# A change to a kernel

A Trainium2 kernel in Tile. Each change is traced through the code before it is run; then its result is given, and at the end why.

## The inputs

From the reference program:

~~~python
D_MODEL = 2048
BATCH = 1
SEQ = 256
DEPTH = 1
N_META = 16
CHUNK = 128
N_BRANCH = 4
BRANCH_W = D_MODEL // 4
EPS = 1e-6
LRU_BLOCKS = 8
LRU_BLOCK_DIM = BRANCH_W // LRU_BLOCKS
LRU_CONV = 4
LRU_PAD = (2, 1)
LRU_C = 8.0
HY_CONV = 3
HY_PAD = (1, 1)
HY_BANDS = 16
HY_EMB = 1 + 2 * HY_BANDS
HY_FFN = 64
HY_SIN_FREQ = 1.0
HY_DECAY_MIN = 3.07
HY_DECAY_MAX = 15.35
HY_FILTER_SCALE = 0.004
RET_HEADS = 4
RET_DK = BRANCH_W // RET_HEADS
RET_DV = BRANCH_W // RET_HEADS
ROPE_BASE = 10000.0
HG_HEADS = 4
HG_EXPAND = BRANCH_W // HG_HEADS
D_FF = -(-8 * D_MODEL // (3 * 256)) * 256
GATE_COLS = N_BRANCH * D_MODEL
MIX_COLS = 14 * BRANCH_W
N_IN_COLS = MIX_COLS + GATE_COLS
F32 = jnp.float32
kernel_name = "hybrid_rglru_hyena_retention_hgrn2_encoder"
~~~

The reference program's inputs, by name, type and shape:

~~~text
x: float32 [1, 256, 2048]
meta: float32 [16, 2048]
norm_mix: float32 [1, 2048]
norm_ffn: float32 [1, 2048]
w_in: float32 [1, 2048, 15360]
lru_conv_w: float32 [1, 4, 512]
lru_conv_b: float32 [1, 512]
lru_wa: float32 [1, 2, 8, 64, 64]
lru_ba: float32 [1, 2, 512]
lru_wx: float32 [1, 2, 8, 64, 64]
lru_bx: float32 [1, 2, 512]
lru_lambda: float32 [1, 2, 512]
hy_conv_w: float32 [1, 3, 1536]
hy_conv_b: float32 [1, 1536]
hy_w1: float32 [1, 33, 64]
hy_b1: float32 [1, 64]
hy_w2: float32 [1, 64, 64]
hy_b2: float32 [1, 64]
hy_w3: float32 [1, 64, 1024]
hy_decay: float32 [1, 1024]
hy_bias: float32 [1, 512]
hgrn_lb_logits: float32 [1, 512]
w_branch_out: float32 [1, 4, 512, 2048]
w_out: float32 [1, 2048, 2048]
ffn_w_gate: float32 [1, 2048, 5632]
ffn_w_up: float32 [1, 2048, 5632]
ffn_w_down: float32 [1, 5632, 2048]
norm_final: float32 [2048]
~~~

## The kernel

This version passes the check below. Parts that the changes do not touch are left out, as marked.

~~~python
import math
from contextlib import ExitStack
import numpy as np
import concourse.bass as bass
import concourse.tile as tile
from concourse import mybir
from concourse.masks import make_identity
F32 = mybir.dt.float32
F32R = mybir.dt.float32r
U8 = mybir.dt.uint8
AF = mybir.ActivationFunctionType
ALU = mybir.AluOpType
PSUM = bass.MemoryType.PSUM
P = 128
D = 2048
SEQ = 256
META = 16
T = SEQ + META
LEAD = 48
W = 512
NW = 4
KT = D // P
EPS = 1e-6
NFREQ = 512
MIX = 14 * W
LEVELS = (64, 32, 16, 8, 4, 2, 1)
GU_HALF = (6, 5)
NS, NH, NT = 7, 6, 8
NPOOL = 2
NWARM = 40
WPAD = 64
WAHEAD = 250
MAGIC = 12582912.0
TWO_PI_1 = 6.28125
TWO_PI_2 = float(np.float32(2 * math.pi - TWO_PI_1))
BORDER = (1, 3, 2, 0)
C_AX, C_AG, C_BU, C_CQ, C_CK, C_CV, C_CG, C_DQ, C_DFF, C_DFB, C_DI, C_DG = 0, 1, 2, 5, 6, 7, 8, 9, 10, 11, 12, 13
def mix_chunks():
    pairs = lambda *cs: [((c, w), (c, w + 1)) for c in cs for w in (0, 2)]
    heads = lambda hp: [((c, 2 * hp), (c, 2 * hp + 1)) for c in (C_DFF, C_DFB, C_DQ, C_DI, C_DG)]
    return {"A": pairs(C_AX, C_AG), "B": [((C_BU + 1, w), (C_BU + 2, w)) for w in range(NW)] + pairs(C_BU),
            "C": pairs(C_CQ, C_CK, C_CV, C_CG), "D": heads(0), "E": heads(1)}
SCHED = "BBBBBCDDDDCBCDECEECCGEECCAGAAGAG"
PCOL = {}
_n = 0
for _name, _w in (("norm_mix", 16), ("ind", P), ("norm_ffn", 16), ("lcw", 16), ("lcb", 4), ("lba", 8), ("lbx", 8), ("lam", 8),
                  ("hcw", 36), ("hcb", 12), ("hbias", 4), ("lb", 4), ("b1", 1), ("b2", 1), ("dec", 8),
                  ("negt", 2), ("nyq", 1), ("fill", 48)):
    PCOL[_name] = _n
    _n += _w
NPAR = _n
def body(tc, a, out):
    nc = tc.nc
    V, G, A, PE = nc.vector, nc.gpsimd, nc.scalar, nc.tensor
    MUL, ADD, SUB = ALU.mult, ALU.add, ALU.subtract
    st = ExitStack()
    pool = lambda name, bufs=1, **k: st.enter_context(tc.tile_pool(name=name, bufs=bufs, **k))
# ... lines 58 to 63 left out
    def ps(name="ps", shape=(P, 512)):
        return psp.tile(list(shape), F32, tag="ps", name=name)
    par = const.tile([P, NPAR], F32, name="par")
    nc.sync.dma_start(par[:, :PCOL["norm_ffn"]], a["par"][:, :PCOL["norm_ffn"]])
    def pc(name, i=0, rows=P):
        return par[:rows, PCOL[name] + i:PCOL[name] + i + 1]
    ident = const.tile([P, P], F32, name="ident")
    make_identity(nc, ident)
    last = {}
    behind = {}
    def after(ins, prev):
        tc.add_manual_dep(ins.ins, prev.ins.name, mybir.DependencyInfo(
            mybir.DependencyClass.NoSync, mybir.DependencyReason.DATA), reason="order at the head")
    wpos = [0]
    first = []
    def piece(kt, cols, dst=None, skip=0):
        i = wpos[0]
        wpos[0] += 1
        with tc.high_priority(offset=WAHEAD if i >= 6 else 0):
            raw = rawp.tile([P, kt, cols], F32, tag="raw", name="raw")
            nc.sync.dma_start(raw, a["w"][i].rearrange("p (k n) -> p k n", k=kt))
            if dst:
                hi, lo = dst
            else:
                hi, lo = [p.tile([P, 1024 + WPAD], F32R, tag=x, name=x)[:, skip:skip + 1024]
                          .rearrange("p (k n) -> p k n", k=kt) for p, x in ((hip, "hi"), (lop, "lo"))]
            if i < NPOOL:
                for j in range(kt):
                    ins = G.tensor_scalar(hi[:, j], raw[:, j], 1.0, 0.0, op0=MUL, op1=ADD)
                    if "G" in last:
                        after(ins, last["G"])
                    ins = G.tensor_tensor(lo[:, j], raw[:, j], hi[:, j].bitcast(F32), op=SUB)
                    last["G"] = ins
            else:
                ins = A.copy(hi, raw)
                if i in behind:
                    after(ins, behind[i][0])
                ins = V.tensor_tensor(lo, raw, hi.bitcast(F32), op=SUB)
                if i in behind:
                    after(ins, behind[i][1])
            if i == 1:
                first.append(ins.ins)
        return hi, lo
    later = []
    def xs_gemm(xh, xl, kts, at=2):
        acc = [accp.tile([P, 512], F32, tag="acc", name=f"acc{t}") for t in range(2)]
# ... lines 110 to 124 left out
    def lut(*args, new=False, **kw):
        ins = A.activation(*args, **kw)
        if new or not group:
            group.append([])
            del group[:-2]
        group[-1].append(ins.ins)
        if len(group) > 1:
            for prev in group[-2]:
                tc.add_manual_dep(ins.ins, prev.name, mybir.DependencyInfo(
                    mybir.DependencyClass.NoSync, mybir.DependencyReason.DATA), reason="table order")
        return ins
    def split(hi, lo, src):
        A.copy(hi, src)
        V.tensor_sub(lo, src, hi.bitcast(F32))
    def rsqrt(dst, ssum, scale):
        V.tensor_scalar(dst, ssum, scale, EPS, op0=MUL, op1=ADD)
        A.activation(dst, dst, AF.Sqrt)
        V.reciprocal(dst, dst)
    np_ = pool("n")
    nh, nl = [np_.tile([P, KT, LEAD + T], F32R, tag=x, name=x)[:, :, LEAD:] for x in ("nh", "nl")]
    gp = pool("g", 12)
    def half(name):
        return gp.tile([P, 512], F32, tag="half", name=name)
    ph1 = ExitStack()
    zp = ph1.enter_context(tc.tile_pool(name="z", bufs=1))
    mx = ExitStack()
    poolm = lambda name, bufs=1, **k: mx.enter_context(tc.tile_pool(name=name, bufs=bufs, **k))
    mc = poolm("mc")
    mp = poolm("mp")
    def S(name, *dims, rows=P, dt=F32):
        return mp.tile([rows, *dims], dt, tag="S", name=name, bufs=NS)
    def H(name, *dims, rows=P, dt=F32):
        if math.prod(dims) <= 512:
            return gp.tile([rows, *dims], dt, tag="half", name=name)
        return mp.tile([rows, *dims], dt, tag="H", name=name, bufs=NH)
    def TT(name, *dims, rows=P, dt=F32):
        return mp.tile([rows, *dims], dt, tag="T", name=name, bufs=NT)
    def tiny(name, *dims, rows=P, dt=F32):
        return mp.tile([rows, *dims], dt, tag="tiny", name=name, bufs=8)
    mlp = H("mlp", 128 + T, rows=64)
    f2 = mc.tile([P, T], F32, name="f2")
    def sine(dst, src, bias):
        x = TT("sx", T, rows=64)
        k = TT("sk", T, rows=64)
        V.tensor_scalar(x, src, bias, None, op0=ADD)
        V.tensor_scalar(k, x, 1.0 / (2 * math.pi), MAGIC, op0=MUL, op1=ADD)
        V.tensor_scalar(k, k, -MAGIC, None, op0=ADD)
        for c in (TWO_PI_1, TWO_PI_2):
            V.scalar_tensor_tensor(x, k, -c, x, op0=MUL, op1=ADD)
        V.tensor_scalar(x, x, 3.1415925, -3.1415925, op0=ALU.min, op1=ALU.max)
        A.activation(dst, x, AF.Sin)
    def sines():
        G.dma_start(mlp, a["mlp"])
        p1 = ps("pf1")
        PE.matmul(p1[:64, :T], mlp[:33, 0:64], mlp[:33, 128:], start=True, stop=True)
        f1 = TT("f1", T, rows=64)
        sine(f1, p1[:64, :T], pc("b1", rows=64))
        p2 = ps("pf2")
        PE.matmul(p2[:64, :T], mlp[:, 64:128], f1, start=True, stop=True)
        sine(f2[:64], p2[:64, :T], pc("b2", rows=64))
        G.memset(f2[64:], 0.0)
    warm = tiny("warm", 1)
    V.memset(warm, 1.0)
    A.activation(warm, warm, AF.Sqrt)
    xm = TT("xm", 256)
    nc.sync.dma_start(xm, a["meta"].rearrange("t (p c) -> (t p) c", p=8))
    xts = []
    for t in range(2):
        halves = [zp.tile([P, 1024], F32, tag=f"z{2 * t + i}", name=f"x{t}_{i}") for i in range(2)]
        for i in range(2):
            nc.sync.dma_start(halves[i], a["x"][t * P:t * P + P, i * 1024:i * 1024 + 1024])
        xts.append(halves)
    nc.sync.dma_start(par[:, PCOL["norm_ffn"]:], a["par"][:, PCOL["norm_ffn"]:])
    ss = tiny("ss", 3, 4)
    rs = tiny("rs", 3)
    def quarter(g, q):
        return xts[g][q // 2][:, q % 2 * 512:q % 2 * 512 + 512]
    dump = H("dump", 256)
    A.activation(dump, xm, AF.Square, accum_out=ss[:, 2, 0:1])
# ... lines 204 to 232 left out
    def rescale(q):
        for t in range(2):
            x, r = quarter(t, q), rs[:, t:t + 1]
            if t == 0:
                ins = A.activation(x, x, AF.Copy, scale=r)
            else:
                ins = V.tensor_scalar(x, x, r, None, op0=MUL)
            after(ins, last["AV"[t]])
            last["AV"[t]] = ins
# ... lines 242 to 256 left out
    def late(eng, ins):
        tc.add_manual_dep(ins.ins, anchor[eng].ins.name, mybir.DependencyInfo(
            mybir.DependencyClass.NoSync, mybir.DependencyReason.DATA), reason="after the norm")
    zl = [zp.tile([P, NW, SEQ], F32R, tag=f"z{b}", name=f"zl{b}") for b in range(4)]
    zh = [zp.tile([P, NW, SEQ], F32R, tag=f"z{4 + b}", name=f"zh{b}") for b in range(4)]
    lbw = mc.tile([P, 2, NW], F32, name="lbw")
    sp = mc.tile([P, 2, 8], F32, name="sp")
    adec = mc.tile([P, 8], F32, name="adec")
    masks = mc.tile([P, len(LEVELS), P], U8, name="masks")
    lower = mc.tile([P, 4, P], F32, name="lower")
    late(1, V.memset(lower, 1.0))
    V.memset(lower[:, :, 0:1], 0.0)
    def mix_chunk(t0):
        acc = [accp.tile([P, T], F32, tag="acc", name=f"mix{c}") for c in range(2)]
        for q in range(4):
            wh, wl = piece(4, 256, skip=16 if t0 else 0)
            for j in range(4):
                k = 4 * q + j
                for c in range(2):
                    s = slice(c * P, c * P + P)
                    o = acc[c][:, t0:T]
                    PE.matmul(o, wh[:, j, s], nh[:, k, t0:T], start=(k == 0), stop=False)
                    PE.matmul(o, wh[:, j, s], nl[:, k, t0:T], start=False, stop=False)
                    PE.matmul(o, wl[:, j, s], nh[:, k, t0:T], start=False, stop=(k == KT - 1))
        return acc
    def put_z(b, w, n, z):
        split(zh[b][:, w:w + n], zl[b][:, w:w + n], z)
    def conv3(dst, src, ct, t0):
        n = T - t0
        w = lambda k: pc("hcw", 3 * ct + k)
        A.activation(dst, src[:, t0:T], AF.Identity, scale=w(1), bias=pc("hcb", ct))
        d0 = 0 if t0 else 1
        V.scalar_tensor_tensor(dst[:, d0:], src[:, t0 + d0 - 1:T - 1], w(0), dst[:, d0:], op0=MUL, op1=ADD)
        V.scalar_tensor_tensor(dst[:, :n - 1], src[:, t0 + 1:T], w(2), dst[:, :n - 1], op0=MUL, op1=ADD)
    spec = [mc.tile([P, 2, W], F32, name=f"spec{f}") for f in range(2)]
    wrap = mc.tile([P, NW, 31], F32, name="wrap")
    fwd = [x.rearrange("p (t a) b -> p t (a b)", t=2) for x in (zh[2], zl[2])]
    def mm3(o, w, x, start, stop):
        for i, (a_, b_) in enumerate(((0, 0), (0, 1), (1, 0))):
            PE.matmul(o, w[a_], x[b_], start=start and i == 0, stop=stop and i == 2)
    def filters():
        sines()
        late(0, A.activation(adec, par[:, PCOL["dec"]:PCOL["dec"] + 8], AF.Abs))
        w3 = S("w3", 1024)
        G.dma_start(w3, a["hy_w3"])
        dec = S("dec", 1024)
        G.dma_start(dec, a["hy_decay"].partition_broadcast(P))
        A.activation(dec, dec, AF.Abs)
        fwd_t = S("fwd_t", 2, NFREQ)
        G.dma_start(fwd_t, a["dft"])
        split(fwd[0], fwd[1], fwd_t)
        hs = [H(f"hs{t}", W) for t in range(2)]
        hd = [H(f"hd{t}", W) for t in range(2)]
        hb = [H(f"hb{t}", W) for t in range(2)]
        for t in range(2):
            e = S("fe", 1024)
            A.activation(e, dec, AF.Exp, scale=pc("negt", t))
            for hf in range(2):
                pf = ps("pf3")
                PE.matmul(pf, f2[:, t * P:t * P + P], w3[:, hf * 512:hf * 512 + 512], start=True, stop=True)
                dst = e[:, 0:512] if hf == 0 else hb[t]
                V.tensor_tensor(dst, pf, e[:, hf * 512:hf * 512 + 512], op=MUL)
            if t == 0:
                V.memset(hb[0][0:1, :], 0.0)
            V.tensor_tensor(hs[t], e[:, 0:512], hb[t], op=ADD)
            V.tensor_tensor(hd[t], e[:, 0:512], hb[t], op=SUB)
        for s in range(4):
            pk = ps("pk")
            if s % 2 == 0:
                src = []
                for x in hs if s == 0 else hd:
                    src.append((H("hh", W, dt=F32R), H("hl", W, dt=F32R)))
                    split(*src[-1], x)
            for t in range(2):
                mm3(pk, [f[:, t, s * P:s * P + P] for f in fwd], src[t], t == 0, t == 1)
                if s == 2 and t == 0:
                    for j in range(2):
                        PE.matmul(pk[0:1, :], pc("nyq"), hb[j], start=False, stop=False)
            A.copy(spec[s % 2][:, s // 2], pk)
        tail = tiny("trow", 31)
        G.dma_start(tail, a["trow"].partition_broadcast(P))
        pw = ps("pw")
        for c in range(8):
            PE.matmul(pw[:, c * 31:c * 31 + 31], w3[:, c * P:c * P + P], f2[:, T - 31:T], start=True, stop=True)
        ew = TT("ew", 8, 31)
        V.tensor_tensor(ew, adec[:, :, None].to_broadcast([P, 8, 31]), tail[:, None, :].to_broadcast([P, 8, 31]), op=MUL)
        A.activation(ew, ew, AF.Exp, scale=-1.0)
        V.tensor_tensor(ew, ew, pw[:, 0:248].rearrange("p (c l) -> p c l", c=8), op=MUL)
        V.memset(wrap, 0.0)
        V.tensor_copy(wrap[:, :, 15:31], ew[:, 0:4, 15:31])
        V.tensor_tensor(wrap[:, :, 16:31], wrap[:, :, 16:31], ew[:, 4:8, 14::-1], op=SUB)
    def mixer_b():
        u = S("u", NW, T)
        for w in range(NW):
            if w == 3:
                with tc.issue_after(first[0]):
                    filters()
            acc = yield 0
            x1 = TT("x1", T)
            conv3(x1, acc[0], NW + w, 0)
            vv = TT("vv", T)
            conv3(vv, acc[1], 2 * NW + w, 0)
            V.tensor_tensor(u[:, w], x1, vv, op=MUL)
        x0 = S("x0", NW, SEQ)
        for wp in range(2):
            acc = yield META - 2
            for c in range(2):
                conv3(x0[:, 2 * wp + c], acc[c], 2 * wp + c, META)
        inv_t = S("inv_t", 4, SEQ)
        G.dma_start(inv_t, a["idft"])
        inv = zh[0], zl[0]
        split(*inv, inv_t)
        fwd_m = H("fwd_m", NFREQ)
        G.dma_start(fwd_m, a["dftm"])
        fwdm = H("fwdm", NFREQ, dt=F32R)
        A.copy(fwdm, fwd_m)
        V.tensor_sub(fwdm[64:96], fwd_m[64:96], fwdm[64:96].bitcast(F32))
# ... lines 374 to 377 left out
        for t in range(3):
            pu = ps("pu")
            for w in range(NW):
                src = u[:, w, META + t * P:META + t * P + P] if t < 2 else um[:, w]
                PE.transpose(pu[:, w * P:w * P + P], src, ident)
            if t < 2:
                split(ut[0][:, t], ut[1][:, t], pu)
            else:
                A.copy(utm, pu)
                V.tensor_sub(utm[32:64], pu[32:64], utm[32:64].bitcast(F32))
        ys = []
        for f in range(2):
            pr = []
            for s in (f, f + 2):
                pu = ps("pd")
                for t in range(2):
                    mm3(pu, [f[:, t, s * P:s * P + P] for f in fwd], [x[:, t] for x in ut], t == 0, False)
                PE.matmul(pu, fwdm[:, s * P:s * P + P], utm, start=False, stop=True)
                pr.append(pu)
            y = [H(f"y{f}{i}", W) for i in range(2)]
            yp = [S(f"y{f}{x}", 2, W, dt=F32R) for x in "hl"]
# ... lines 399 to 407 left out
            if f == 0:
                G.tensor_copy(y[0][0:1], rr[0:1])
                G.tensor_copy(y[1][0:1], ii[0:1])
            for i in range(2):
                split(yp[0][:, i], yp[1][:, i], y[i])
            ys.append(yp)
        prod = S("prod", NW, META, META)
        win = bass.AP(tensor=wrap.tensor, offset=wrap.offset, ap=[list(wrap.ap[0]), [31, NW], [1, META], [1, META]])
        V.tensor_tensor(prod, win, u[:, :, META - 1::-1][:, :, None, :].to_broadcast([P, NW, META, META]), op=MUL)
        ycor = tiny("ycor", NW, META)
        V.tensor_reduce(ycor, prod, op=ADD, axis=mybir.AxisListType.X)
        for wp in range(2):
            z = H("zb", 2, SEQ)
            py = ps("py")
            for c in range(2):
                w = 2 * wp + c
                for s in range(4):
                    mm3(py[:, c * SEQ:c * SEQ + SEQ], [y[:, s // 2, w * P:w * P + P] for y in ys[s % 2]],
                        [x[:, s] for x in inv], s == 0, s == 3)
            for c in range(2):
                w = 2 * wp + c
                V.scalar_tensor_tensor(z[:, c], u[:, w, META:], pc("hbias", w), py[:, c * SEQ:c * SEQ + SEQ],
                                       op0=MUL, op1=ADD)
            wsl = slice(2 * wp, 2 * wp + 2)
            V.tensor_tensor(z[:, :, SEQ - META:], z[:, :, SEQ - META:], ycor[:, wsl], op=ADD)
            V.tensor_tensor(z, z, x0[:, wsl], op=MUL)
            put_z(1, 2 * wp, 2, z)
        yield
    def head_out(b, pos, gate, group, h0=0):
        n = len(pos)
        on = [H(f"on{i}", 4, P) for i in range(n)]
        rs = tiny("rsh", 4 * n)
        if group:
            mv = tiny("mv", 4 * n, 2)
            for i in range(4 * n):
                bs = tiny("bs", 6)
                V.bn_stats(bs, pos[i // 4][:, i % 4 * P:i % 4 * P + P])
                V.bn_aggr(mv[:, i], bs)
            rsqrt(rs, mv[:, :, 1], 1.0)
        else:
            ss = tiny("ssh", 4 * n)
            for i in range(4 * n):
                A.activation(on[i // 4][:, i % 4], pos[i // 4][:, i % 4 * P:i % 4 * P + P], AF.Square,
                             accum_out=ss[:, i:i + 1])
            rsqrt(rs, ss, 1.0 / P)
        for m in range(n):
            for j in range(4):
                i = 4 * m + j
                src = pos[m][:, j * P:j * P + P]
                if group:
                    V.tensor_scalar(on[m][:, j], src, mv[:, i, 0:1], rs[:, i:i + 1], op0=SUB, op1=MUL)
                else:
                    V.tensor_scalar(on[m][:, j], src, rs[:, i:i + 1], None, op0=MUL)
            pt = ps("pt")
            for j in range(4):
                PE.transpose(pt[:, j * P:j * P + P], on[m][:, j], ident)
            z = H("zz", 2, SEQ)
            V.tensor_tensor(z, pt.rearrange("p (h t) -> p h t", h=2), gate[:, 2 * m:2 * m + 2], op=MUL)
            put_z(b, h0 + 2 * m, 2, z)
    def silu(dst, src):
        n = dst.shape[-1]
        sg = TT("sg", n)
        A.activation(sg, src, AF.Sigmoid)
        V.tensor_tensor(dst, src, sg, op=MUL)
    ready = []
    def mixer_d(hp):
        if not ready:
            ready.append(True)
            with tc.issue_after(first[0]):
                logit = par[:, PCOL["lb"]:PCOL["lb"] + NW]
                late(1, V.tensor_tensor(lbw[:, 0], logit, logit, op=SUB))
                A.activation(lbw[:, 0], lbw[:, 0], AF.Exp)
                V.reciprocal(lbw[:, 1], lbw[:, 0])
# ... lines 481 to 487 left out
        acc = yield 0
# ... lines 489 to 492 left out
        fb = H("fb", 2, SEQ)
        acc = yield META
        for c in range(2):
            h = 2 * hp + c
            A.activation(fb[:, c], acc[c][:, META:], AF.Sigmoid)
            V.tensor_scalar(fb[:, c], fb[:, c], lbw[:, 1, h:h + 1], lbw[:, 0, h:h + 1], op0=MUL, op1=ADD)
        q = H("q", 2, SEQ)
        acc = yield META
        for c in range(2):
            silu(q[:, c], acc[c][:, META:])
        vi = H("vi", 2, T)
        acc = yield 0
        for c in range(2):
            A.copy(vi[:, c], acc[c])
        gt = H("gt", 2, SEQ)
        acc = yield META
        for c in range(2):
            silu(gt[:, c], acc[c][:, META:])
        bs = H("bs", 4, P)
        A.activation(bs.rearrange("p (h c) t -> p h (c t)", h=2), ff[:, :, META:], AF.Ln)
        bm = tiny("bm", 2, META)
        A.activation(bm, ff[:, :, 0:META], AF.Ln)
# ... lines 515 to 528 left out
        kb = H("kb", 2, SEQ)
        V.tensor_scalar(kb, fb, -1.0, 1.0, op0=MUL, op1=ADD)
        kfs = kf[:, :, META:]
        vt = H("vt", 2, 2 * P)
        vtm = H("vtm", 2 * P)
        pv = ps("pv")
        for c in range(2):
# ... lines 536 to 548 left out
        for i in range(4):
            s = slice(i * P, i * P + P)
            PE.matmul(psd[:, s], ksf[:, s], qf[:, s], start=True, stop=True)
        A.copy(sc.rearrange("p c n -> p (c n)"), psd)
        for li, m in enumerate(LEVELS):
            nb = 512 // (2 * m)
            ex = S("ex", 2, 512)
            blk = lambda t: t.rearrange("p (n t) -> p n t", t=2 * m)
# ... lines 557 to 572 left out
            for i in range(4):
                s = slice(i * P, i * P + P)
                PE.matmul(pl[:, s], qk[:, 1, s], qk[:, 0, s], start=True, stop=True)
            V.copy_predicated(sc, masks[:, li][:, None, :].to_broadcast([P, 4, P]),
                              pl.rearrange("p (c n) -> p c n", c=4))
        hc = lambda t, c: t.rearrange("p (h c) t -> p h c t", h=2)[:, :, c]
        cx = [TT(f"cx{i}", 2, P) for i in range(5)]
        V.tensor_tensor(ptot, ptot, hc(pe, 0)[:, :, P - 1:P], op=ADD)
        V.tensor_tensor(cx[0], ptot.to_broadcast([P, 2, P]), hc(pe, 0), op=SUB)
# ... lines 582 to 597 left out
        V.tensor_tensor(km[:, 1], km[:, 0], btot.to_broadcast([P, 2, META]), op=ADD)
        A.activation(km, km, AF.Exp)
        V.tensor_tensor(km, km, kf[:, :, 0:META][:, None].to_broadcast([P, 2, 2, META]), op=MUL)
        sx = H("sx_", 4, P)
        px = ps("px")
        pm = ps("pm")
        for c in range(2):
            PE.matmul(px[:, (2 * c) * P:(2 * c + 1) * P], cx[4][:, c], cx[0][:, c], start=True, stop=True)
            PE.matmul(px[:, (2 * c + 1) * P:(2 * c + 2) * P], cx[3][:, c], cx[2][:, c], start=True, stop=True)
            PE.matmul(pm[:, (2 * c) * P:(2 * c + 1) * P], kmp[:, 0, c], cx[1][:, c], start=True, stop=True)
            PE.matmul(pm[:, (2 * c + 1) * P:(2 * c + 2) * P], kmp[:, 1, c], cx[2][:, c], start=True, stop=True)
        A.copy(sx.rearrange("p c n -> p (c n)"), px)
        sm = H("sm", 4, P)
        A.copy(sm.rearrange("p c n -> p (c n)"), pm)
        po = ps("po")
        for c in range(2):
            for t in range(2):
                i = 2 * c + t
                o = po[:, i * P:i * P + P]
                PE.matmul(o, sc[:, i], vt[:, t, c * P:c * P + P], start=True, stop=False)
                PE.matmul(o, sx[:, i], vt[:, 1 - t, c * P:c * P + P], start=False, stop=False)
                PE.matmul(o, sm[:, i], vtm[:, c * P:c * P + P], start=False, stop=True)
        head_out(3, [po], gt, False, 2 * hp)
        yield
    def mixer_c():
        rope = H("rope", 2, T)
        with tc.issue_after(first[0]):
            G.dma_start(rope, a["rope"])
        def rotate(x, n):
            y = S("rot", NW, n)
            G.dma_start(y[0:64], x[64:128])
            G.dma_start(y[64:128], x[0:64])
            cs = rope[:, 0, T - n:][:, None, :].to_broadcast([P, NW, n])
            sn = rope[:, 1, T - n:][:, None, :].to_broadcast([P, NW, n])
            V.tensor_tensor(x, x, cs, op=MUL)
            V.tensor_tensor(y, y, sn, op=MUL)
            V.tensor_tensor(x, x, y, op=ADD)
        cq = S("cq", NW, SEQ)
        for hp in range(2):
            acc = yield META
            for c in range(2):
                A.copy(cq[:, 2 * hp + c], acc[c][:, META:])
        rotate(cq, SEQ)
        ck = S("ck", NW, T)
        for hp in range(2):
            acc = yield 0
            for c in range(2):
                A.copy(ck[:, 2 * hp + c], acc[c])
        rotate(ck, T)
        cv = S("cv", NW, T)
        for hp in range(2):
            acc = yield 0
            for c in range(2):
                A.copy(cv[:, 2 * hp + c], acc[c])
        vt = S("cvt", 2, W)
        vtm = H("cvtm", W)
        for t0, dst in ((META, vt[:, 0]), (META + P, vt[:, 1]), (0, vtm)):
            pv = ps("pv")
            for h in range(NW):
                PE.transpose(pv[:, h * P:h * P + P], cv[:, h, t0:t0 + P], ident)
            A.copy(dst, pv)
        cg = S("cg", NW, SEQ)
        for hp in range(2):
            acc = yield META
            for c in range(2):
                silu(cg[:, 2 * hp + c], acc[c][:, META:])
        pos = []
        for hp in range(2):
            po = ps("poc")
            for c in range(2):
                h = 2 * hp + c
                dm = H("dm", 2, SEQ)
                G.dma_start(dm, a["decay"][:, h])
                dmm = TT("dmm", SEQ)
                G.dma_start(dmm, a["decaym"][:, h])
                pc_ = ps("psc")
                for t in range(2):
                    PE.matmul(pc_[:, t * SEQ:t * SEQ + SEQ], ck[:, h, META + t * P:META + t * P + P], cq[:, h],
                              start=True, stop=True)
                pcm = ps("pscm")
                PE.matmul(pcm[:, 0:SEQ], ck[:, h, 0:P], cq[:, h], start=True, stop=True)
                V.tensor_tensor(dm, pc_.rearrange("p (t n) -> p t n", t=2), dm, op=MUL)
                V.tensor_tensor(dmm, pcm[:, 0:SEQ], dmm, op=MUL)
                for t in range(2):
                    o = po[:, (2 * c + t) * P:(2 * c + t + 1) * P]
                    i = slice(t * P, t * P + P)
                    v_ = slice(h * P, h * P + P)
                    PE.matmul(o, dm[:, 0, i], vt[:, 0, v_], start=True, stop=False)
                    PE.matmul(o, dm[:, 1, i], vt[:, 1, v_], start=False, stop=False)
                    PE.matmul(o, dmm[:, i], vtm[:, v_], start=False, stop=True)
            pos.append(po)
        head_out(2, pos, cg, True)
        yield
    def mixer_a():
        with tc.issue_after(first[0]):
            lam = par[:, PCOL["lam"]:PCOL["lam"] + 8]
            s1, s2, s3 = tiny("s1", 8), tiny("s2", 8), tiny("s3", 8)
            late(0, A.activation(s1, lam, AF.Abs))
            A.activation(s1, s1, AF.Exp, scale=-1.0)
            V.tensor_scalar(s2, s1, 2.0, None, op0=ADD)
# ... lines 698 to 704 left out
            V.tensor_tensor(s3, s3, s1, op=MUL)
            late(1, V.tensor_scalar(s2, lam, -1.0, 0.0, op0=MUL, op1=ALU.max))
            V.scalar_tensor_tensor(s3, s3, 2.0, s2, op0=MUL, op1=ADD)
            V.tensor_scalar(sp[:, 0], s3, 8.0, None, op0=MUL)
# ... lines 709 to 712 left out
        xc = S("xc", NW, T)
        for wp in range(2):
            acc = yield 0
            for c in range(2):
                w = 2 * wp + c
                tap_ = lambda k: pc("lcw", 4 * w + k)
                o = xc[:, w]
                A.activation(o, acc[c], AF.Identity, scale=tap_(2), bias=pc("lcb", w))
                V.scalar_tensor_tensor(o[:, 2:], acc[c][:, :T - 2], tap_(0), o[:, 2:], op0=MUL, op1=ADD)
                V.scalar_tensor_tensor(o[:, 1:], acc[c][:, :T - 1], tap_(1), o[:, 1:], op0=MUL, op1=ADD)
                V.scalar_tensor_tensor(o[:, :T - 1], acc[c][:, 1:], tap_(3), o[:, :T - 1], op0=MUL, op1=ADD)
        rr, gg = [], []
        for d in range(2):
            t0 = META * d
            n = T - t0
            r = S(f"r{d}", NW, n)
            g = S(f"gi{d}", NW, n)
            for w in range(NW):
                for j, (dst, bias) in enumerate(((r, "lba"), (g, "lbx"))):
                    pg = ps("pg")
                    PE.matmul(pg[:, :n], lruw[d][:, 2 * w + j], xc[:, w, t0:], start=True, stop=True)
                    lut(dst[:, w], pg[:, :n], AF.Sigmoid, bias=pc(bias, NW * d + w), new=(d == w == j == 0))
            V.tensor_tensor(g, g, xc[:, :, t0:], op=MUL)
            rr.append(r)
            gg.append(g)
        aas = []
        for d in range(2):
            r, n = rr[d], T - META * d
            aa = S(f"aa{d}", NW, n)
            aas.append(aa)
            for w in range(NW):
                i = NW * d + w
                lut(aa[:, w], r[:, w], AF.Exp, scale=sp[:, 1, i:i + 1], new=(d == w == 0))
                lut(r[:, w], r[:, w], AF.Tanh, scale=sp[:, 0, i:i + 1])
            for w in range(NW):
                sq = TT("sq", n)
                V.tensor_tensor(sq, aa[:, w], aa[:, w], op=MUL)
                V.scalar_tensor_tensor(r[:, w], sq, 1.0, r[:, w], op0=ADD, op1=MUL)
        for d in range(2):
            lut(rr[d], rr[d], AF.Sqrt, new=(d == 0))
        for d in range(2):
            g, aa = gg[d], aas[d]
            V.tensor_tensor(g, g, rr[d], op=MUL)
            for w in range(NW):
                o = (slice(None), w, slice(None, None, -1 if d else 1))
                V.tensor_tensor_scan(g[o], aa[o], g[o], 0.0, op0=MUL, op1=ADD)
        hsum = gg[1]
        V.tensor_tensor(hsum, hsum, gg[0][:, :, META:], op=ADD)
        for wp in range(2):
            acc = yield META
            z = H("za", 2, SEQ)
            for c in range(2):
                lut(z[:, c], acc[c][:, META:], AF.Gelu_apprx_tanh, new=(wp == c == 0))
            V.tensor_tensor(z, z, hsum[:, 2 * wp:2 * wp + 2], op=MUL)
            put_z(0, 2 * wp, 2, z)
        yield
    sigs = {}
    nsh, nsl = nh[:, :, META:], nl[:, :, META:]
    def gate(d, b, first=False):
        acc = xs_gemm(nsh, nsl, range(KT))
        for t in range(2):
            s = half("sig")
            lut(s, acc[t], AF.Sigmoid, new=first and t == 0)
            sigs[d, b, t] = s
    mixers = {"A": mixer_a(), "B": mixer_b(), "C": mixer_c(), "D": mixer_d(0), "E": mixer_d(1)}
    wants = {}
    border = iter(BORDER)
    for m in SCHED:
        if m == "G":
            gate(0, next(border))
        else:
            if m not in wants:
                wants[m] = next(mixers[m])
            wants[m] = mixers[m].send(mix_chunk(wants[m]))
    mx.close()
    mgp = ph1.enter_context(tc.tile_pool(name="mg", bufs=3))
    mtp = ph1.enter_context(tc.tile_pool(name="mt", bufs=1))
    mth = mtp.tile([P, KT, SEQ], F32R, name="mth")
    mtl = mtp.tile([P, KT, SEQ], F32R, name="mtl")
    def up(d):
        mg = [mgp.tile([P, 512], F32, tag="mg", name="mg") for _ in range(2)]
        for i, b in enumerate(BORDER):
            acc = xs_gemm(zh[b], zl[b], range(NW))
            for t in range(2):
                s = sigs.pop((d, b, t))
                if i == 0:
                    V.tensor_tensor(mg[t], acc[t], s, op=MUL)
                else:
                    V.tensor_tensor(s, acc[t], s, op=MUL)
                    G.tensor_tensor(mg[t], mg[t], s, op=ADD)
        def turn(t):
            pt = ps("ptm")
            for j in range(4):
                PE.transpose(pt[:, j * P:j * P + P], mg[t][:, j * P:j * P + P], ident)
            o = (slice(None), slice(4 * d, 4 * d + 4), slice(t * P, t * P + P))
            split(mth[o], mtl[o], pt.rearrange("p (k n) -> p k n", k=4))
# ... lines 809 to 814 left out
    n2h = np_.tile([P, KT, SEQ], F32R, tag="nh", name="n2h")
    n2l = np_.tile([P, KT, SEQ], F32R, tag="nl", name="n2l")
    ssum = const.tile([P, 2, 2, 4], F32, name="ssum")
    rstd = const.tile([P, 2, 2], F32, name="rstd")
    hh = {}
    def sumsq(i, t, d):
        dump = half("dump")
        A.activation(dump, hh[t, d], AF.Square, accum_out=ssum[:, i, t, d:d + 1])
    def norm(i):
        V.tensor_reduce(rstd[:, i], ssum[:, i], op=ADD, axis=mybir.AxisListType.X)
        rsqrt(rstd[:, i], rstd[:, i], 1.0 / D)
    for d in range(4):
        acc = xs_gemm(mth, mtl, range(KT))
# ... lines 828 to 832 left out
        def turn(d, kp):
            pt = ps("pt2")
            for j in range(2):
                for t in range(2):
                    c = (2 * kp + j) * P
                    PE.transpose(pt[:, j * SEQ + t * P:j * SEQ + t * P + P], hh[t, d][:, c:c + P], ident)
            for j in range(2):
                k = 4 * d + 2 * kp + j
                src = pt[:, j * SEQ:j * SEQ + SEQ]
                A.activation(n2h[:, k], src, AF.Copy, scale=pc("norm_ffn", k))
                V.scalar_tensor_tensor(n2l[:, k], src, pc("norm_ffn", k), n2h[:, k].bitcast(F32), op0=MUL, op1=SUB)
# ... lines 844 to 849 left out
    hidh = [hid_p.tile([P, 4 * n, SEQ], F32R, tag=f"hid{i}h", name=f"hidh{i}") for i, n in enumerate(GU_HALF)]
    hidl = [hid_p.tile([P, 4 * n, SEQ], F32R, tag=f"hid{i}l", name=f"hidl{i}") for i, n in enumerate(GU_HALF)]
# ... lines 852 to 854 left out
        def turn(t, s):
            pt = ps("pth")
            for j in range(4):
                PE.transpose(pt[:, j * P:j * P + P], s[:, j * P:j * P + P], ident)
            o = (slice(None), slice(4 * c, 4 * c + 4), slice(t * P, t * P + P))
            split(hidh[part][o], hidl[part][o], pt.rearrange("p (k n) -> p k n", k=4))
# ... lines 861 to 865 left out
    def add(acc, t, d, last):
        V.tensor_tensor(hh[t, d], acc, hh[t, d], op=ADD)
        if last:
            sumsq(1, t, d)
            G.tensor_tensor(hh[t, d], hh[t, d], nf[:, d * 512:d * 512 + 512], op=MUL)
    def down(part, ds):
        for d in ds:
            acc = xs_gemm(hidh[part], hidl[part], range(4 * GU_HALF[part]))
            for t in range(2):
                add(acc[t], t, d, part == 1)
    def finish(t):
        r = rstd[:, 1, t:t + 1]
        V.tensor_reduce(r, ssum[:, 1, t], op=ADD, axis=mybir.AxisListType.X)
        rsqrt(r, r, 1.0 / D)
        for d in range(4):
            if d % 2:
                A.activation(hh[t, d], hh[t, d], AF.Copy, scale=r)
            else:
                V.tensor_scalar(hh[t, d], hh[t, d], r, None, op0=MUL)
            nc.sync.dma_start(out[t * P:t * P + P, d * 512:d * 512 + 512], hh[t, d])
# ... lines 886 to 891 left out
    nf = pool("nf").tile([P, D], F32, name="nf")
# ... lines 893 to 896 left out
    held = [[p.tile([P, m, 2, 512], F32R, tag=tag + x, name="held") for p, m, tag in
             ((hid_p, 6, "hid0"), (np_, n - 6, "n"))] for x in "hl"]
    held = [h[0][:, i] if i < 6 else h[1][:, i - 6] for i in range(n) for h in held]
    for i in range(n):
        piece(2, 512, dst=(held[2 * i], held[2 * i + 1]))
    for t in range(2):
        acc = accp.tile([P, 512], F32, tag="acc", name="last")
# ... lines 904 to 918 left out
    pos = n / f32(T - 1)
# ... lines 920 to 943 left out
    dec = np.zeros((T, 4, SEQ))
# ... lines 945 to 955 left out
def cols(v):
    v = np.asarray(v)
    return v.reshape(-1, P).T
def pack(inp):
# ... lines 960 to 962 left out
    ws = []
    def rows(w, kt):
        g = w.shape[0] // (P * kt)
        ws.append(w.reshape(g, kt, P, w.shape[1]).transpose(0, 2, 1, 3).reshape(g, P, kt * w.shape[1]))
    wg = w_in[:, MIX:]
    wb = inp["w_branch_out"][0]
    def w_gates(d, bs=BORDER):
        for b in bs:
            rows(wg[:, b * D + d * 512:b * D + d * 512 + 512], 2)
# ... lines 972 to 978 left out
    def w_up(d):
        for b in BORDER:
            rows(wb[b][:, d * 512:d * 512 + 512], 2)
# ... lines 982 to 987 left out
    def w_gu(c):
        rows(inp["ffn_w_gate"][0][:, c * 512:c * 512 + 512], 2)
        rows(inp["ffn_w_up"][0][:, c * 512:c * 512 + 512], 2)
    def w_down(part):
        r0 = 0 if part == 0 else 512 * GU_HALF[0]
        for d in range(4):
            rows(inp["ffn_w_down"][0][r0:r0 + 512 * GU_HALF[part], d * 512:d * 512 + 512], 2)
# ... lines 995 to 1001 left out
    par = np.zeros((P, NPAR), np.float32)
    def put(name, v):
        par[:v.shape[0], PCOL[name]:PCOL[name] + v.shape[1]] = v
# ... lines 1005 to 1034 left out
    mlp = np.zeros((64, 128 + T), np.float32)
# ... lines 1036 to 1041 left out
def kernel(**inputs):
# ... lines 1043 to 1046 left out
    for name, v in pack(inputs).items():
        arrays[f"in_{name}_dram"] = v
        args[name] = nc.dram_tensor(f"in_{name}_dram", v.shape, mybir.dt.from_np(v.dtype), kind="ExternalInput").ap()
    out = nc.dram_tensor("out_0_dram", (SEQ, D), F32, kind="ExternalOutput").ap()
# ... lines 1051 to 1055 left out
~~~

## The check

Each version is built for the chip and then run in the instruction-level simulator with its race detector on. The run must end, and the outputs must be finite and agree with the reference within bounds. A version can fail by a data race, a semaphore race, a deadlock, NaN or inf, wrong values, a read of memory that it has not written, or a refusal by the build. The simulator fills memory that was never written with NaN and refuses most reads of bytes that still belong to an earlier tile. Tile gives a tile its slot at its first write; tiles of one tag take their slots in the order in which the code first writes them, while other ready work may be reordered; a deadlock over slots is found when the kernel is built.

## Change 1, to the kernel above

~~~diff
--- before.py
+++ after.py
@@ -29,6 +29,7 @@
 NPOOL = 2
 NWARM = 40
 WPAD = 64
+RATE = 1.6
 WAHEAD = 250
 MAGIC = 12582912.0
 TWO_PI_1 = 6.28125
@@ -40,7 +41,7 @@
     heads = lambda hp: [((c, 2 * hp), (c, 2 * hp + 1)) for c in (C_DFF, C_DFB, C_DQ, C_DI, C_DG)]
     return {"A": pairs(C_AX, C_AG), "B": [((C_BU + 1, w), (C_BU + 2, w)) for w in range(NW)] + pairs(C_BU),
             "C": pairs(C_CQ, C_CK, C_CV, C_CG), "D": heads(0), "E": heads(1)}
-SCHED = "BBBBBCDDDDCBCDECEECCGEECCAGAAGAG"
+SCHED = "BBBBBBDDDDDCCCCCCEEEEECCGGGAAAAG"
 PCOL = {}
 _n = 0
 for _name, _w in (("norm_mix", 16), ("ind", P), ("norm_ffn", 16), ("lcw", 16), ("lcb", 4), ("lba", 8), ("lbx", 8), ("lam", 8),
@@ -74,9 +75,28 @@
     def after(ins, prev):
         tc.add_manual_dep(ins.ins, prev.ins.name, mybir.DependencyInfo(
             mybir.DependencyClass.NoSync, mybir.DependencyReason.DATA), reason="order at the head")
+    mixers, wants, busy, credit = {}, {}, [], [0.0]
+    def go(m, acc=None):
+        r = mixers[m].send(acc)
+        if r is not None and r < 0:
+            credit[0] += r
+            if m not in busy:
+                busy.append(m)
+        else:
+            wants[m] = r
+            if m in busy:
+                busy.remove(m)
+    def beside():
+        credit[0] = min(credit[0] + RATE, 2 * RATE)
+        while busy and credit[0] > 0:
+            go(busy[0])
+    def through(m):
+        while m in busy:
+            go(m)
     wpos = [0]
     first = []
     def piece(kt, cols, dst=None, skip=0):
+        beside()
         i = wpos[0]
         wpos[0] += 1
         with tc.high_priority(offset=WAHEAD if i >= 6 else 0):
@@ -173,16 +193,6 @@
             V.scalar_tensor_tensor(x, k, -c, x, op0=MUL, op1=ADD)
         V.tensor_scalar(x, x, 3.1415925, -3.1415925, op0=ALU.min, op1=ALU.max)
         A.activation(dst, x, AF.Sin)
-    def sines():
-        G.dma_start(mlp, a["mlp"])
-        p1 = ps("pf1")
-        PE.matmul(p1[:64, :T], mlp[:33, 0:64], mlp[:33, 128:], start=True, stop=True)
-        f1 = TT("f1", T, rows=64)
-        sine(f1, p1[:64, :T], pc("b1", rows=64))
-        p2 = ps("pf2")
-        PE.matmul(p2[:64, :T], mlp[:, 64:128], f1, start=True, stop=True)
-        sine(f2[:64], p2[:64, :T], pc("b2", rows=64))
-        G.memset(f2[64:], 0.0)
     warm = tiny("warm", 1)
     V.memset(warm, 1.0)
     A.activation(warm, warm, AF.Sqrt)
@@ -295,16 +305,28 @@
         for i, (a_, b_) in enumerate(((0, 0), (0, 1), (1, 0))):
             PE.matmul(o, w[a_], x[b_], start=start and i == 0, stop=stop and i == 2)
     def filters():
-        sines()
-        late(0, A.activation(adec, par[:, PCOL["dec"]:PCOL["dec"] + 8], AF.Abs))
-        w3 = S("w3", 1024)
-        G.dma_start(w3, a["hy_w3"])
-        dec = S("dec", 1024)
-        G.dma_start(dec, a["hy_decay"].partition_broadcast(P))
+        with tc.issue_after(first[0]):
+            G.dma_start(mlp, a["mlp"])
+            late(0, A.activation(adec, par[:, PCOL["dec"]:PCOL["dec"] + 8], AF.Abs))
+            w3 = S("w3", 1024)
+            G.dma_start(w3, a["hy_w3"])
+            dec = S("dec", 1024)
+            G.dma_start(dec, a["hy_decay"].partition_broadcast(P))
+            fwd_t = S("fwd_t", 2, NFREQ)
+            G.dma_start(fwd_t, a["dft"])
+        p1 = ps("pf1")
+        PE.matmul(p1[:64, :T], mlp[:33, 0:64], mlp[:33, 128:], start=True, stop=True)
+        f1 = TT("f1", T, rows=64)
+        sine(f1, p1[:64, :T], pc("b1", rows=64))
+        yield -2.4
+        p2 = ps("pf2")
+        PE.matmul(p2[:64, :T], mlp[:, 64:128], f1, start=True, stop=True)
+        sine(f2[:64], p2[:64, :T], pc("b2", rows=64))
+        G.memset(f2[64:], 0.0)
+        yield -2.4
         A.activation(dec, dec, AF.Abs)
-        fwd_t = S("fwd_t", 2, NFREQ)
-        G.dma_start(fwd_t, a["dft"])
         split(fwd[0], fwd[1], fwd_t)
+        yield -1.2
         hs = [H(f"hs{t}", W) for t in range(2)]
         hd = [H(f"hd{t}", W) for t in range(2)]
         hb = [H(f"hb{t}", W) for t in range(2)]
@@ -320,6 +342,7 @@
                 V.memset(hb[0][0:1, :], 0.0)
             V.tensor_tensor(hs[t], e[:, 0:512], hb[t], op=ADD)
             V.tensor_tensor(hd[t], e[:, 0:512], hb[t], op=SUB)
+            yield -2.6
         for s in range(4):
             pk = ps("pk")
             if s % 2 == 0:
@@ -333,6 +356,7 @@
                     for j in range(2):
                         PE.matmul(pk[0:1, :], pc("nyq"), hb[j], start=False, stop=False)
             A.copy(spec[s % 2][:, s // 2], pk)
+            yield (-1.2 if s % 2 == 0 else -0.1)
         tail = tiny("trow", 31)
         G.dma_start(tail, a["trow"].partition_broadcast(P))
         pw = ps("pw")
@@ -345,12 +369,12 @@
         V.memset(wrap, 0.0)
         V.tensor_copy(wrap[:, :, 15:31], ew[:, 0:4, 15:31])
         V.tensor_tensor(wrap[:, :, 16:31], wrap[:, :, 16:31], ew[:, 4:8, 14::-1], op=SUB)
+        yield
     def mixer_b():
         u = S("u", NW, T)
         for w in range(NW):
             if w == 3:
-                with tc.issue_after(first[0]):
-                    filters()
+                go("F")
             acc = yield 0
             x1 = TT("x1", T)
             conv3(x1, acc[0], NW + w, 0)
@@ -362,10 +386,13 @@
             acc = yield META - 2
             for c in range(2):
                 conv3(x0[:, 2 * wp + c], acc[c], 2 * wp + c, META)
+        yield -0.01
+        through("F")
         inv_t = S("inv_t", 4, SEQ)
         G.dma_start(inv_t, a["idft"])
         inv = zh[0], zl[0]
         split(*inv, inv_t)
+        yield -1.2
         fwd_m = H("fwd_m", NFREQ)
         G.dma_start(fwd_m, a["dftm"])
         fwdm = H("fwdm", NFREQ, dt=F32R)
@@ -385,6 +412,7 @@
             else:
                 A.copy(utm, pu)
                 V.tensor_sub(utm[32:64], pu[32:64], utm[32:64].bitcast(F32))
+            yield -0.7
         ys = []
         for f in range(2):
             pr = []
@@ -408,14 +436,17 @@
             if f == 0:
                 G.tensor_copy(y[0][0:1], rr[0:1])
                 G.tensor_copy(y[1][0:1], ii[0:1])
+            yield -3.9
             for i in range(2):
                 split(yp[0][:, i], yp[1][:, i], y[i])
             ys.append(yp)
+            yield -1.2
         prod = S("prod", NW, META, META)
         win = bass.AP(tensor=wrap.tensor, offset=wrap.offset, ap=[list(wrap.ap[0]), [31, NW], [1, META], [1, META]])
         V.tensor_tensor(prod, win, u[:, :, META - 1::-1][:, :, None, :].to_broadcast([P, NW, META, META]), op=MUL)
         ycor = tiny("ycor", NW, META)
         V.tensor_reduce(ycor, prod, op=ADD, axis=mybir.AxisListType.X)
+        yield -2.0
         for wp in range(2):
             z = H("zb", 2, SEQ)
             py = ps("py")
@@ -432,6 +463,7 @@
             V.tensor_tensor(z[:, :, SEQ - META:], z[:, :, SEQ - META:], ycor[:, wsl], op=ADD)
             V.tensor_tensor(z, z, x0[:, wsl], op=MUL)
             put_z(1, 2 * wp, 2, z)
+            yield -2.2
         yield
     def head_out(b, pos, gate, group, h0=0):
         n = len(pos)
@@ -443,6 +475,8 @@
                 bs = tiny("bs", 6)
                 V.bn_stats(bs, pos[i // 4][:, i % 4 * P:i % 4 * P + P])
                 V.bn_aggr(mv[:, i], bs)
+                if i % 4 == 3:
+                    yield -1.6
             rsqrt(rs, mv[:, :, 1], 1.0)
         else:
             ss = tiny("ssh", 4 * n)
@@ -464,6 +498,7 @@
             z = H("zz", 2, SEQ)
             V.tensor_tensor(z, pt.rearrange("p (h t) -> p h t", h=2), gate[:, 2 * m:2 * m + 2], op=MUL)
             put_z(b, h0 + 2 * m, 2, z)
+            yield -2.4
     def silu(dst, src):
         n = dst.shape[-1]
         sg = TT("sg", n)
@@ -508,6 +543,7 @@
         acc = yield META
         for c in range(2):
             silu(gt[:, c], acc[c][:, META:])
+        yield -0.01
         bs = H("bs", 4, P)
         A.activation(bs.rearrange("p (h c) t -> p h (c t)", h=2), ff[:, :, META:], AF.Ln)
         bm = tiny("bm", 2, META)
@@ -529,6 +565,7 @@
         kb = H("kb", 2, SEQ)
         V.tensor_scalar(kb, fb, -1.0, 1.0, op0=MUL, op1=ADD)
         kfs = kf[:, :, META:]
+        yield -3.6
         vt = H("vt", 2, 2 * P)
         vtm = H("vtm", 2 * P)
         pv = ps("pv")
@@ -550,6 +587,7 @@
             s = slice(i * P, i * P + P)
             PE.matmul(psd[:, s], ksf[:, s], qf[:, s], start=True, stop=True)
         A.copy(sc.rearrange("p c n -> p (c n)"), psd)
+        yield -0.4
         for li, m in enumerate(LEVELS):
             nb = 512 // (2 * m)
             ex = S("ex", 2, 512)
@@ -575,6 +613,7 @@
                 PE.matmul(pl[:, s], qk[:, 1, s], qk[:, 0, s], start=True, stop=True)
             V.copy_predicated(sc, masks[:, li][:, None, :].to_broadcast([P, 4, P]),
                               pl.rearrange("p (c n) -> p c n", c=4))
+            yield -3.4
         hc = lambda t, c: t.rearrange("p (h c) t -> p h c t", h=2)[:, :, c]
         cx = [TT(f"cx{i}", 2, P) for i in range(5)]
         V.tensor_tensor(ptot, ptot, hc(pe, 0)[:, :, P - 1:P], op=ADD)
@@ -598,6 +637,7 @@
         V.tensor_tensor(km[:, 1], km[:, 0], btot.to_broadcast([P, 2, META]), op=ADD)
         A.activation(km, km, AF.Exp)
         V.tensor_tensor(km, km, kf[:, :, 0:META][:, None].to_broadcast([P, 2, 2, META]), op=MUL)
+        yield -4.0
         sx = H("sx_", 4, P)
         px = ps("px")
         pm = ps("pm")
@@ -617,7 +657,8 @@
                 PE.matmul(o, sc[:, i], vt[:, t, c * P:c * P + P], start=True, stop=False)
                 PE.matmul(o, sx[:, i], vt[:, 1 - t, c * P:c * P + P], start=False, stop=False)
                 PE.matmul(o, sm[:, i], vtm[:, c * P:c * P + P], start=False, stop=True)
-        head_out(3, [po], gt, False, 2 * hp)
+        yield -0.1
+        yield from head_out(3, [po], gt, False, 2 * hp)
         yield
     def mixer_c():
         rope = H("rope", 2, T)
@@ -638,12 +679,14 @@
             for c in range(2):
                 A.copy(cq[:, 2 * hp + c], acc[c][:, META:])
         rotate(cq, SEQ)
+        yield -3.6
         ck = S("ck", NW, T)
         for hp in range(2):
             acc = yield 0
             for c in range(2):
                 A.copy(ck[:, 2 * hp + c], acc[c])
         rotate(ck, T)
+        yield -3.8
         cv = S("cv", NW, T)
         for hp in range(2):
             acc = yield 0
@@ -656,11 +699,13 @@
             for h in range(NW):
                 PE.transpose(pv[:, h * P:h * P + P], cv[:, h, t0:t0 + P], ident)
             A.copy(dst, pv)
+            yield -0.1
         cg = S("cg", NW, SEQ)
         for hp in range(2):
             acc = yield META
             for c in range(2):
                 silu(cg[:, 2 * hp + c], acc[c][:, META:])
+        yield -0.01
         pos = []
         for hp in range(2):
             po = ps("poc")
@@ -678,6 +723,7 @@
                 PE.matmul(pcm[:, 0:SEQ], ck[:, h, 0:P], cq[:, h], start=True, stop=True)
                 V.tensor_tensor(dm, pc_.rearrange("p (t n) -> p t n", t=2), dm, op=MUL)
                 V.tensor_tensor(dmm, pcm[:, 0:SEQ], dmm, op=MUL)
+                yield -1.0
                 for t in range(2):
                     o = po[:, (2 * c + t) * P:(2 * c + t + 1) * P]
                     i = slice(t * P, t * P + P)
@@ -686,7 +732,7 @@
                     PE.matmul(o, dm[:, 1, i], vt[:, 1, v_], start=False, stop=False)
                     PE.matmul(o, dmm[:, i], vtm[:, v_], start=False, stop=True)
             pos.append(po)
-        head_out(2, pos, cg, True)
+        yield from head_out(2, pos, cg, True)
         yield
     def mixer_a():
         with tc.issue_after(first[0]):
@@ -721,6 +767,14 @@
                 V.scalar_tensor_tensor(o[:, 2:], acc[c][:, :T - 2], tap_(0), o[:, 2:], op0=MUL, op1=ADD)
                 V.scalar_tensor_tensor(o[:, 1:], acc[c][:, :T - 1], tap_(1), o[:, 1:], op0=MUL, op1=ADD)
                 V.scalar_tensor_tensor(o[:, :T - 1], acc[c][:, 1:], tap_(3), o[:, :T - 1], op0=MUL, op1=ADD)
+        zs = []
+        for wp in range(2):
+            acc = yield META
+            z = H("za", 2, SEQ)
+            for c in range(2):
+                lut(z[:, c], acc[c][:, META:], AF.Gelu_apprx_tanh, new=(wp == c == 0))
+            zs.append(z)
+        yield -0.01
         rr, gg = [], []
         for d in range(2):
             t0 = META * d
@@ -733,6 +787,7 @@
                     PE.matmul(pg[:, :n], lruw[d][:, 2 * w + j], xc[:, w, t0:], start=True, stop=True)
                     lut(dst[:, w], pg[:, :n], AF.Sigmoid, bias=pc(bias, NW * d + w), new=(d == w == j == 0))
             V.tensor_tensor(g, g, xc[:, :, t0:], op=MUL)
+            yield -1.3
             rr.append(r)
             gg.append(g)
         aas = []
@@ -748,6 +803,7 @@
                 sq = TT("sq", n)
                 V.tensor_tensor(sq, aa[:, w], aa[:, w], op=MUL)
                 V.scalar_tensor_tensor(r[:, w], sq, 1.0, r[:, w], op0=ADD, op1=MUL)
+            yield -3.0
         for d in range(2):
             lut(rr[d], rr[d], AF.Sqrt, new=(d == 0))
         for d in range(2):
@@ -756,15 +812,15 @@
             for w in range(NW):
                 o = (slice(None), w, slice(None, None, -1 if d else 1))
                 V.tensor_tensor_scan(g[o], aa[o], g[o], 0.0, op0=MUL, op1=ADD)
+            yield -3.8
         hsum = gg[1]
         V.tensor_tensor(hsum, hsum, gg[0][:, :, META:], op=ADD)
+        yield -1.2
         for wp in range(2):
-            acc = yield META
-            z = H("za", 2, SEQ)
-            for c in range(2):
-                lut(z[:, c], acc[c][:, META:], AF.Gelu_apprx_tanh, new=(wp == c == 0))
+            z = zs[wp]
             V.tensor_tensor(z, z, hsum[:, 2 * wp:2 * wp + 2], op=MUL)
             put_z(0, 2 * wp, 2, z)
+            yield -1.2
         yield
     sigs = {}
     nsh, nsl = nh[:, :, META:], nl[:, :, META:]
@@ -774,16 +830,21 @@
             s = half("sig")
             lut(s, acc[t], AF.Sigmoid, new=first and t == 0)
             sigs[d, b, t] = s
-    mixers = {"A": mixer_a(), "B": mixer_b(), "C": mixer_c(), "D": mixer_d(0), "E": mixer_d(1)}
-    wants = {}
+    mixers.update({"A": mixer_a(), "B": mixer_b(), "C": mixer_c(), "D": mixer_d(0), "E": mixer_d(1), "F": filters()})
     border = iter(BORDER)
     for m in SCHED:
         if m == "G":
             gate(0, next(border))
         else:
+            if m not in wants and m == "A":
+                for x in mixers:
+                    through(x)
             if m not in wants:
-                wants[m] = next(mixers[m])
-            wants[m] = mixers[m].send(mix_chunk(wants[m]))
+                go(m)
+            through(m)
+            go(m, mix_chunk(wants[m]))
+    for m in mixers:
+        through(m)
     mx.close()
     mgp = ph1.enter_context(tc.tile_pool(name="mg", bufs=3))
     mtp = ph1.enter_context(tc.tile_pool(name="mt", bufs=1))
~~~

### Trace

1. Hunks in order.
 - `RATE = 1.6` is added.
 - `SCHED` is reordered.
 - `go`, `beside` and `through` are added with `mixers`, `wants`, `busy` and `credit`; `piece` calls `beside()` first.
 - `sines` is folded into `filters`, now a generator with its DMAs except `trow` hoisted; tags S, half, T, tiny, ps.
 - `mixer_b` starts F at `w == 3`, drains it with `through("F")`, and yields in its tail.
 - `head_out` becomes a generator, entered by `yield from`.
 - `mixer_d` and `mixer_c` get negative yields.
 - `mixer_a` takes its last two chunks early into `zs` (tag half).
 - The driver loop uses `go`/`through`, with drains before A and before `mx.close()`.

2. Schedule letters. The new string is B6 D5 C6 E5 C2 G3 A4 G1, 32 in all. The demands match `mix_chunks`: B 4+2, D and E 5, C 8, A 4, and four gates for `BORDER`. The A pairs are AX, AX, AG, AG, and the generator takes two `yield 0` and then two `yield META`, the same order. The loop in `pack` that orders the weights is left out; whether it follows `SCHED` is not printed.

3. Generator protocol. Could an accumulator be sent to a negative yield, or a generator be entered while it is running? The driver does `through(m)` and then `go(m, mix_chunk(wants[m]))`, so m is out of `busy` before its pieces run, and `beside` only enters `busy[0]`. `go("F")` inside `mixer_b` enters a different generator. A wanted 0 is not below 0, so it is stored. The final bare `yield` gives None and clears `busy`, so no StopIteration arises. Pieces ahead of `mixers.update` see an empty `busy`. `first[0]` is set at piece 1, well before F starts.

4. Context leakage. `beside()` stands before `with tc.high_priority`, so mixer code takes no priority from a piece. In `filters`, no yield stands inside `with tc.issue_after(first[0])`. Both contexts close properly.

5. F by hand. After the third B chunk credit is 3.2, and F's first stage leaves 0.8. In chunk 4 piece 1 gives 2.4, then the -2.4 stage leaves about 0; by piece 2 the -1.2 and -2.6 stages leave -2.2; piece 4 reaches 1.0 and the second `fe` round runs. In chunk 5 the four spectrum stages and the end run by about piece 3. S tiles at most are u, w3, dec, fwd_t and two `fe`: six of seven. `f1` and `mlp` are written before their yield and read after it, under the same names. `f2[64:]` is set before `pf3` reads f2.

6. B tail. It starts after chunk 6 with credit near 3.2 and costs about 20; D chunks give 6.4 each, so it ends in D chunk 3. S: u, x0 and four `yp` make six, and prod is the seventh. Is that tight enough to lock? D's printed S use is only in its tail, which comes later. The `py` matmuls read `yp` without needing `prod`, so those four slots can be freed anyway. The earlier order even had `cq` live there, which makes eight; that independence explains why it built.

7. Shared scratch. `fwd` is `zh[2]`/`zl[2]` and `inv` is `zh[0]`/`zl[0]`. Could C's `put_z(2, ...)` be traced ahead of B's last `fwd` read, so that the dependency points the wrong way? C writes it in `head_out`, after the late "CC" chunks; B ended during D. A writes `zh[0]` only after `through(x)` over all mixers. The order of uses stays right. `spec` and `wrap` are completed by `through("F")` at the head of B's tail.

8. D tail beside C. Its yields sum to 3.6 + 0.4 + 7·3.4 + 4.0 + 0.1 + 2.4 = 34.3. Six C chunks hold 24 pieces; with the cap on the first that gives about 3.2 + 23·1.6 = 40, less 7.4 for the two rotations, 32.6. The last stage before D's end starts at 31.9, so it runs before the E chunks, and only the bare end remains. D's and E's `vi`, `fb` and `q` therefore do not compete in code order. S then holds cq, ck, cv and a `rot` or the level's `ex`; other level tiles are left out. `through("C")` after a rotation performs no further work than reaching `yield 0`.

9. E tail beside "CC" and gates. The supply before A is about 3.2 + 49.6 = 52.8, against E's 34.3 plus C's 12.0. `busy` is served first in, first out, so E ends during the second gate, then C ends before A. Is `through(x)`, which visits C before E, then able to mix their PSUM tiles? Both are already gone, so it has nothing to run. Half slots in E's tail: `cvtm` plus two `sig` from the first gate, the same three that the earlier order had (one gate and `cvtm` before E's last chunk). S adds `cg` to cq, ck and cvt, making four, leaving three for the levels' transient tiles. Some level tiles are in left-out lines, so this count is not complete.

10. PSUM across yields. `po` in C is held across the -1.0 yields, yet only gates run meanwhile, and their printed results come from `xs_gemm` accumulators (its body is left out), not tag ps. E holds `po` across -0.1; C's `silu` in between takes no ps tile. The most in C is two `poc`, `psc` and `pscm`, as in straight order. Accumulation in `po` opens and closes each region before the next; the added yield precedes the three matmuls, not between them, so no group is split.

11. tiny and T. In `head_out` `mv` lives over -1.6 while `bs` rotates; `rs` is written after. With `cx` (five T tiles) held over -4.0, C's `sg` may wait, but E's px matmuls do not depend on `sg`. No cycle appears.

12. A. Both `za` tiles are now live through the tail: six `sig`, two `za`, then two more `sig` make ten of twelve half slots. S: r0, gi0, r1, gi1, aa0 and aa1 are six of seven, with C and E drained. `z = zs[wp]` is written by the Gelu calls above it under that name. `gate` adds its Sigmoid to whichever `lut` group is current, the Sqrt group by credit (8.6 spent by then through Exp, 12.4 through the first scan). Its edges point to earlier instructions only; no loop in the graph. The Trainium skill's ScalarE page says that a table missing from the active set gives silent garbage, but also that the compiler places a load before each activation needing one, so mixing costs time only.

13. End. `for m in mixers: through(m)` empties A's remainder before `mx.close()`, so every `zh[b]` is written before `up` reads it. Later pieces find `busy` empty.

14. Weighing. Nothing printed shows a stale read or a slot cycle. The riskiest new access is C's write into `zh[2]`, which served as the transform table; it is closed by B's tail ending in D's third chunk, and for A by the drain `for x in mixers: through(x)`. The residual risk is a slot deadlock in D's or E's left-out tiles, above all tag S with `cg` live. The forecast is a pass.

Verdict before the run: it passes the check (chance of passing: 73 in 100).

### Result

The version passed the check.

## Why change 1 passed

A near version deadlocked:

~~~text
DeadlockException: Deadlock detected!
Tile y1l_2211 (needed by I-2283, InstTensorTensor from kernel.py::158) is waiting for a slot of tag 'S' of pool 'mp' (bufs=7); all of that tag's slots are held by ck_1870, cq_1095, u_297, x0_964, y0h_2050, y0l_2051, y1h_2210.
Tile mix0_3018 (needed by I-3026, InstMatmult from kernel.py::288) is waiting for a slot of tag 'acc' of pool 'acc' (bufs=4); all of that tag's slots are held by mix0_2731, mix0_2858, mix1_2732, mix1_2859.
[cut]
~~~

From that version to this one (the hunks that bear on the fault; 10 others are left out):

~~~diff
--- before.py
+++ after.py
@@ -42,5 +42,5 @@
     return {"A": pairs(C_AX, C_AG), "B": [((C_BU + 1, w), (C_BU + 2, w)) for w in range(NW)] + pairs(C_BU),
             "C": pairs(C_CQ, C_CK, C_CV, C_CG), "D": heads(0), "E": heads(1)}
-SCHED = "BBBBBCDDDDCBCDECEECCEECCAAGGGAAG"
+SCHED = "BBBBBBDDDDDCCCCCCEEEEECCGGGAAAAG"
 PCOL = {}
 _n = 0
~~~

The place at issue is tag `S` (7 slots) in the spread tail of `mixer_b`. From the second `yp` pair, `u`, `x0` and four `yp` hold six, and `prod` is the seventh.

The near version also yielded inside that tail, but its `SCHED` "BBBBBCDDDDCBCDECEECC…" puts two C chunks before the sixth B and a third right after it. So `ck` is written while the tail is unfinished. The message counts exactly that: `ck_1870`, `cq_1095`, `u_297`, `x0_964`, `y0h_2050`, `y0l_2051` and `y1h_2210` hold all seven, and `y1l_2211` waits. The `py` matmuls need both parts of `ys`, so no B tile frees. `cq` and `ck` are read until C's late `psc`/`pscm` matmuls, after `cv`, `cvt` and `cg`, which need later `S` slots. The full `acc` tag is likely the backlog of chunks whose readers are stuck behind this.

Now "BBBBBBDDDDDC…" ends B's tail in the third D chunk, before any C tile is written. In the kernel before the change the old order was safe because the tail ran unbroken inside the sixth B's `send`, before `ck`; only `cq` stood beside it.

The deciding rule is the check's text: slots go at first write, in code order within a tag.

On a chip. No chip run of this version is shown, and a pass in the simulator leaves that open.

The trace in hindsight. The forecast was right. Step 6 decided it: it counts six `S` tiles plus `prod` and ends B's tail in D chunk 3; a recount of the yields gives 19.91 and the same chunk. It counted `cq` beside the tail under the old order but did not test `ck`, the eighth tile that breaks it once the tail is spread. Two side remarks are off, without effect: steps 10 and 11 set C's `silu` (its `sg`) against E's held `po` and `cx`, but by the printed credits C's last `silu` follows its eighth chunk, and E writes `cx` and `po` only in the gates after it. The result settles the doubts about the weight order in `pack` (step 2) and about unseen `S` and half tiles in `mixer_d` (steps 8, 9, 14), which rested on left-out lines. Step 14 did name tag `S` as the residual risk, but in D's or E's tail with `cg` live; the near run broke on `S` in B's tail.

To carry over. When a generator's tail is spread over later work by yields, recount each shared tag at every tile's first write with the other generators' long-lived tiles included, and, where they do not fit the tag's slots together, check in the schedule that the tail ends before they are written.
